# A change to a kernel

A Trainium2 kernel in Tile for eight cores. Each change is traced through the code before it is run; then its result is given, and at the end why.

## The inputs

From the reference program:

~~~python
D_MODEL = 1024
BATCH = 1
SEQ = 512
DEPTH = 2
MIX_W = 768
XATT_HEADS = 4
XATT_DH = 64
XATT_W = XATT_HEADS * XATT_DH
MEM_LEN = 256
CONV_K = 3
ML_HEADS = 6
ML_DH = MIX_W // ML_HEADS
CHUNK = 128
D_IN_CONV = 3 * MIX_W + XATT_W
D_IN_MLSTM = 4 * MIX_W + 2 * ML_HEADS + XATT_W
N_CONV = (DEPTH + 1) // 2
N_MLSTM = DEPTH // 2
N_EXPERTS = 32
N_GROUPS = 8
EXPERTS_PER_GROUP = N_EXPERTS // N_GROUPS
TOP_K = 2
D_FF = 512
MOE_BLOCK = 128
ALPHA = (2.0 * DEPTH) ** 0.25
BETA = (8.0 * DEPTH) ** -0.25
LN_EPS = 1e-5
kernel_name = "hybrid_conv_mlstm_xattn_moe_deepnorm"
_drawn_inputs = setup_float32
def setup_float32(seed: int = 0) -> dict:
    key = jax.random.key(0)
    ks = jax.random.split(key, 20)
    f32 = jnp.float32
    nrm = lambda k, s, sc: jax.random.normal(k, s, f32) * sc
    gate_i = nrm(ks[5], (N_MLSTM, ML_HEADS), 0.1)
    gate_f = jax.random.uniform(ks[6], (N_MLSTM, ML_HEADS), f32, 3.0, 6.0)
    return {
        "x": nrm(ks[0], (BATCH, SEQ, D_MODEL), 1.0),
        "mem": nrm(ks[1], (BATCH, MEM_LEN, D_MODEL), 1.0),
        "conv_w_in": nrm(ks[2], (N_CONV, D_MODEL, D_IN_CONV), D_MODEL ** -0.5),
        "conv_w": nrm(ks[3], (N_CONV, CONV_K, MIX_W), CONV_K ** -0.5),
        "mlstm_w_in": nrm(ks[4], (N_MLSTM, D_MODEL, D_IN_MLSTM), D_MODEL ** -0.5),
        "mlstm_gate_b": jnp.concatenate([gate_i, gate_f], axis=-1),
        "mlstm_norm_g": 1.0 + nrm(ks[7], (N_MLSTM, MIX_W), 0.02),
        "w_kv_mem": nrm(ks[8], (DEPTH, D_MODEL, 2 * XATT_W), D_MODEL ** -0.5),
        "w_out": nrm(ks[9], (DEPTH, MIX_W + XATT_W, D_MODEL), (MIX_W + XATT_W) ** -0.5 * BETA),
        "ln1_g": 1.0 + nrm(ks[10], (DEPTH, D_MODEL), 0.02),
        "ln1_b": nrm(ks[11], (DEPTH, D_MODEL), 0.02),
        "ln2_g": 1.0 + nrm(ks[12], (DEPTH, D_MODEL), 0.02),
        "ln2_b": nrm(ks[13], (DEPTH, D_MODEL), 0.02),
        "router_w": nrm(ks[14], (D_MODEL, N_EXPERTS), D_MODEL ** -0.5),
        "router_b": nrm(ks[15], (N_EXPERTS,), 0.01),
        "w_gate": nrm(ks[16], (DEPTH, N_EXPERTS, D_MODEL, D_FF), D_MODEL ** -0.5),
        "w_up": nrm(ks[17], (DEPTH, N_EXPERTS, D_MODEL, D_FF), D_MODEL ** -0.5),
        "w_down": nrm(ks[18], (DEPTH, N_EXPERTS, D_FF, D_MODEL), D_FF ** -0.5 * BETA),
    }
def setup_float32(seed=0):
    import zlib
    import numpy as np
    out = dict(_drawn_inputs(seed))
    spreads = {}
    factors = {'mlstm_norm_g': 3.743}
    for name, (base, spread) in spreads.items():
        noise = np.random.default_rng([zlib.crc32(name.encode()), seed]).standard_normal(out[name].shape)
        drawn = base * np.exp(spread * noise) if base else spread * noise
        out[name] = __import__('jax').numpy.asarray(drawn.astype(out[name].dtype))
    for name, factor in factors.items():
        out[name] = (out[name] * factor).astype(out[name].dtype)
    return out
def setup_inputs():
    return {k: jnp.asarray(v).astype(jnp.bfloat16) for k, v in setup_float32(0).items()}
~~~

## The kernel

This version passes the check below. Parts that the changes do not touch are left out, as marked.

~~~python
from concourse import bass, mybir
BF = mybir.dt.bfloat16
F32 = mybir.dt.float32
U32 = mybir.dt.uint32
ALU = mybir.AluOpType
ACTF = mybir.ActivationFunctionType
AX = mybir.AxisListType
ALPHA = 4.0 ** 0.25
EPS = 1e-5
GROUPS = [list(range(8))]
NEG = -1e30
def input_shard_spec():
# ... lines 13 to 18 left out
def kernel(tc, ins, outs):
# ... lines 20 to 22 left out
    V, S, G, T, SP = nc.vector, nc.scalar, nc.gpsimd, nc.tensor, nc.sync
    import contextlib
    with contextlib.ExitStack() as st, nc.allow_non_contiguous_dma(reason="head and column slices"):
        const = st.enter_context(tc.sbuf_pool(name="const", bufs=1))
        wpool = st.enter_context(tc.sbuf_pool(name="wexp", bufs=12))
        act = st.enter_context(tc.sbuf_pool(name="act", bufs=1))
        tmp = st.enter_context(tc.sbuf_pool(name="tmp", bufs=2))
        ps = st.enter_context(tc.psum_pool(name="ps", bufs=4))
        pt = st.enter_context(tc.psum_pool(name="pt", bufs=1))
        pacc = st.enter_context(tc.psum_pool(name="pacc", bufs=1))
        def mmps():
            return ps.tile([128, 512], F32, name="mm")
        xrow = act.tile([128, 4, 1024], BF, name="xrow", tag="xa8")
        xsrc = ins["x"][0].rearrange("(i p) d -> p i d", p=128)
        for i in range(4):
            (S if i % 2 else SP).dma_start(out=xrow[:, i], in_=xsrc[:, i])
        wc = act.tile([128, 8, 352], BF, name="wc", tag="wmix")
        cwi = ins["conv_w_in"][0]
        SP.dma_start(
            out=wc[:, :, 288:352],
            in_=cwi[:, bass.ds((pid // 2) * 64 + 2304, 64)].rearrange("(k p) f -> p k f", p=128),
        )
        wk = ins["w_kv_mem"]
        wkv0 = act.tile([128, 8, 96], BF, name="wkv0", tag="wif4")
        mrow = act.tile([128, 2, 1024], BF, name="mrow", tag="m4a")
        S.dma_start(out=mrow[:], in_=ins["mem"][0].rearrange("(i p) d -> p i d", p=128))
        SP.dma_start(out=wkv0[:, :, 0:64], in_=wk[0][:, bass.ds((pid // 2) * 64, 64)].rearrange("(k p) f -> p k f", p=128))
        SP.dma_start(out=wkv0[:, :, 64:96], in_=wk[0][:, bass.ds(pid * 32 + 256, 32)].rearrange("(k p) f -> p k f", p=128))
        for j in (1, 2, 0):
            SP.dma_start(
                out=wc[:, :, j * 96 : (j + 1) * 96],
                in_=cwi[:, bass.ds(pid * 96 + j * 768, 96)].rearrange("(k p) f -> p k f", p=128),
            )
        cwb = const.tile([96, 3], BF, name="cwb")
        SP.dma_start(out=cwb[:], in_=ins["conv_w"][0][:, bass.ds(pid * 96, 96)].rearrange("t p -> p t"))
        xz = const.tile([128, 512], BF, name="xz")
        for fh in range(2):
            SP.dma_start(out=xz[fh * 64 : fh * 64 + 64, :], in_=ins["x"][0][bass.ds(pid * 64, 64), fh * 512 : fh * 512 + 512])
        rwb = const.tile([128, 8, 32], BF, name="rwb")
# ... lines 62 to 76 stand in the diff
        G.memset(identf[:], 0.0)
        G.affine_select(out=identf[:], in_=identf[:], compare_op=ALU.not_equal, fill=1.0, base=0, pattern=[[-1, 128]], channel_multiplier=1)
        ident = const.tile([128, 128], BF, name="ident")
        V.tensor_copy(out=ident[:], in_=identf[:])
        ident2 = const.tile([128, 4, 64], BF, name="ident2")
        G.memset(ident2[:], 0.0)
        sumq = const.tile([128, 16], F32, name="sumq")
        V.tensor_reduce(out=sumq[:], in_=identf[:].rearrange("p (r q) -> p q r", r=8), axis=AX.X, op=ALU.add)
        for i in range(4):
            V.tensor_copy(out=ident2[:, i, 16 * i : 16 * i + 16], in_=sumq[:])
        ustrict = const.tile([128, 128], BF, name="ustrict")
        G.memset(ustrict[:], 1.0)
        G.affine_select(out=ustrict[:], in_=ustrict[:], compare_op=ALU.is_gt, fill=0.0, base=0, pattern=[[1, 128]], channel_multiplier=-1)
        onesb = const.tile([128, 128], BF, name="onesb")
# ... lines 91 to 97 stand in the diff
        V.tensor_copy(out=swapf[:, 0:64], in_=identf[:, 64:128])
        V.tensor_copy(out=swapf[:, 64:128], in_=identf[:, 0:64])
        aident = const.tile([128, 128], F32, name="aident")
        V.tensor_scalar(out=aident[:], in0=identf[:], scalar1=ALPHA, scalar2=None, op0=ALU.mult)
        iotap = const.tile([128, 64], F32, name="iotap")
        G.iota(iotap[:], pattern=[[1, 64]], base=10000, channel_multiplier=0, allow_small_or_imprecise_dtypes=True)
        thr = const.tile([128, 8], F32, name="thr")
# ... lines 105 to 114 stand in the diff
        G.memset(epsc[:], EPS)
        one1 = const.tile([1, 1], F32, name="one1")
        G.memset(one1[:], 1.0)
        hist = []
        def sync_dep(inst, on, why):
            if isinstance(on, list):
                for o in on:
                    sync_dep(inst, o, why)
                return
            tc.add_manual_dep(
                inst.ins, on.ins.name,
                mybir.DependencyInfo(mybir.DependencyClass.Sync, mybir.DependencyReason.DATA),
                reason=why,
            )
        def stream(pieces, after=None):
            for dst, src in pieces:
                i = SP.dma_start(out=dst, in_=src)
                if len(hist) >= 3:
                    sync_dep(i, hist[-3], "at most three streamed loads in flight")
                if after is not None:
                    sync_dep(i, after, "behind the exchange")
                hist.append(i)
        def expert_pieces(l):
            res, pieces = {}, []
            for e0 in (0, 2):
                for e, i in ((e0, 0), (e0, 1), (e0 + 1, 0), (e0 + 1, 1), (e0, 2), (e0 + 1, 2)):
                    t = wpool.tile([128, 4, 1024] if i == 2 else [128, 8, 512], BF, name="wx")
                    res[e, i] = t
                    src = ins[("w_gate", "w_up", "w_down")[i]][l, e].rearrange("(k p) f -> p k f", p=128)
                    n = 2 if i == 2 else 4
                    for h in range(2):
                        pieces.append((t[:, n * h : n * h + n], src[:, n * h : n * h + n]))
            return res, pieces
        def wout_pieces(l):
            t = act.tile([128, 8, 1024], BF, name="wout")
            w = ins["w_out"][l]
# ... lines 151 to 160 left out
        def transpose_block(dst, srcs, evac):
            p = pt.tile([128, 4, 128], BF, name="tr")
            for i, s in enumerate(srcs):
                T.transpose(p[:, i, :], s, ident[:])
            evac(out=dst, in_=p[:, 0 : len(srcs), :])
        def exchange(dst, src, stream=None, **kw):
            with tc.collective(replica_groups=GROUPS, shared_outs=[dst], sems=1, stream=stream) as cc:
# ... lines 168 to 177 left out
        def warm(n, after):
            p = mmps()
            for i in range(n):
                m = T.matmul(out=p[:], lhsT=ident[:], rhs=xz[:], start=True, stop=True, skip_group_check=True)
                if i == 0:
                    sync_dep(m, after, "not before the exchange")
        def layer_norm(z, g, b, name, first="b"):
            bs = tmp.tile([128, 6], F32, name="bs")
            V.bn_stats(out=bs[:], in_=z[:])
            sp = mmps()
            T.matmul(out=sp[:, 0:6], lhsT=identf[:], rhs=bs[:], start=True, stop=True)
            T.matmul(out=sp[:, 6:12], lhsT=swapf[:], rhs=bs[:], start=True, stop=True)
            mv = tmp.tile([128, 2], F32, name="mv")
            V.bn_aggr(out=mv[:], in_=sp[:, 0:12])
            ve = tmp.tile([128, 1], F32, name="ve")
            V.tensor_scalar(out=ve[:], in0=mv[:, 1:2], scalar1=EPS, scalar2=None, op0=ALU.add)
            rs = tmp.tile([128, 1], F32, name="rs")
            G.tensor_tensor(out=rs[:], in0=ve[:], in1=mhalf[:, 0:1], op=ALU.pow)
            t1 = tmp.tile([128, 512], F32, name="t1", tag="f512")
            V.scalar_tensor_tensor(out=t1[:], in0=z[:], scalar=mv[:, 0:1], in1=g[:], op0=ALU.subtract, op1=ALU.mult)
            xb = act.tile([128, 512], BF, name="xb")
            xf = None if first == "only b" else act.tile([128, 512], F32, name=name + "f", tag="xres")
            def scaled(o, lo, hi):
                return V.scalar_tensor_tensor(out=o[:, lo:hi], in0=t1[:, lo:hi], scalar=rs[:, 0:1], in1=b[:, lo:hi], op0=ALU.mult, op1=ALU.add)
            if first == "f":
                for h in (0, 256):
                    scaled(xf, h, h + 256)
                done = S.copy(out=xb[:], in_=xf[:])
            elif first == "b":
                done = scaled(xb, 0, 512)
                scaled(xf, 0, 512)
            else:
                for h in (0, 256):
                    done = scaled(xb, h, h + 256)
            return xf, xb, done
        def resid(xf, after=None):
# ... lines 214 to 218 left out
        def softmax_pT(q, kT, base, pT):
            for half in range(2):
                sc = mmps()
                for i in range(2):
                    t0 = (half * 2 + i) * 128
# ... lines 224 to 228 left out
                sm = tmp.tile([128, 2], F32, name="sm")
                p = tmp.tile([128, 2, 256], BF, name="p")
                for i in range(2):
                    S.activation(out=p[:, i], in_=sc[:, i * 256 : i * 256 + 256], func=ACTF.Exp, bias=nmx[:, i : i + 1], scale=0.125, accum_out=sm[:, i : i + 1])
                rc = tmp.tile([128, 2], F32, name="rc")
                V.reciprocal(out=rc[:], in_=sm[:])
                for i in range(2):
                    V.tensor_scalar(out=p[:, i], in0=p[:, i], scalar1=rc[:, i : i + 1], scalar2=None, op0=ALU.mult)
                tp = pt.tile([128, 4, 128], BF, name="tr")
                for m in range(2):
                    for i in range(2):
                        T.transpose(tp[:, m * 2 + i, :], p[:, i, m * 128 : m * 128 + 128], ident[:])
                V.tensor_copy(out=pT[:, :, half * 256 : half * 256 + 256], in_=tp[:].rearrange("p (m i) t -> p m (i t)", m=2))
        def out_proj(z, hall, w):
            for r in range(8):
                for fh in range(2):
                    T.matmul(out=z[fh * 64 : fh * 64 + 64, :], lhsT=hall[:, r, :], rhs=w[:, r, fh * 512 : fh * 512 + 512], start=False, stop=(r == 7), skip_group_check=True)
        def router(x1f):
            x1T = tmp.tile([128, 4, 128], F32, name="x1T", tag="f512")
            p = mmps()
            for c in range(4):
                T.transpose(p[:, c * 128 : c * 128 + 128], x1f[:, c * 128 : c * 128 + 128], identf[:])
            S.copy(out=x1T[:, 0:2].rearrange("p c t -> p (c t)"), in_=p[:, 0:256])
            V.tensor_copy(out=x1T[:, 2:4].rearrange("p c t -> p (c t)"), in_=p[:, 256:512])
            lg = mmps()
            for i, (c, fh) in enumerate((c, fh) for c in range(4) for fh in range(2)):
                T.matmul(out=lg[0:64, 0:32], lhsT=x1T[:, c, fh * 64 : fh * 64 + 64], rhs=rwf[:, fh * 4 + c, :], start=(i == 0), stop=(i == 7))
            sc = tmp.tile([64, 32], F32, name="sc")
            lgdone = S.activation(out=sc[:], in_=lg[0:64, 0:32], func=ACTF.Sigmoid)
            sel = tmp.tile([64, 8, 2, 2], F32, name="sel")
            self_ = sel[:].rearrange("p g a b -> p (g a b)")
            V.tensor_tensor(out=self_, in0=sc[:], in1=rbf[:], op=ALU.add)
            M = tmp.tile([64, 8, 2], F32, name="M")
            A = tmp.tile([64, 8, 2], F32, name="A")
            V.tensor_tensor(out=M[:], in0=sel[:, :, :, 0], in1=sel[:, :, :, 1], op=ALU.max)
            V.tensor_tensor(out=A[:], in0=sel[:, :, :, 0], in1=sel[:, :, :, 1], op=ALU.add)
            gs = tmp.tile([64, 8], F32, name="gs")
            ga = tmp.tile([64, 8], F32, name="ga")
            V.tensor_tensor(out=gs[:], in0=M[:, :, 0], in1=M[:, :, 1], op=ALU.add)
            V.tensor_tensor(out=ga[:], in0=A[:, :, 0], in1=A[:, :, 1], op=ALU.max)
            V.tensor_tensor(out=gs[:], in0=gs[:], in1=ga[:], op=ALU.max)
            mx8 = tmp.tile([64, 8], F32, name="mx8")
            ix8 = tmp.tile([64, 8], U32, name="ix8")
            V.max(out=mx8[:], in_=gs[:])
            V.max_index(out=ix8[:], in_max=mx8[:], in_values=gs[:])
            pen = tmp.tile([64, 8], F32, name="pen")
            V.tensor_tensor(out=pen[:], in0=iota[0:64, 0:8], in1=ix8[:, 0:1].to_broadcast([64, 8]), op=ALU.not_equal)
            V.scalar_tensor_tensor(
                out=sel[:].rearrange("p g a b -> p g (a b)"), in0=pen[:].unsqueeze(2).to_broadcast([64, 8, 4]), scalar=NEG,
                in1=sel[:].rearrange("p g a b -> p g (a b)"), op0=ALU.mult, op1=ALU.add,
            )
            mx8b = tmp.tile([64, 8], F32, name="mx8b")
            ix8b = tmp.tile([64, 8], U32, name="ix8b")
            V.max(out=mx8b[:], in_=self_)
            V.max_index(out=ix8b[:], in_max=mx8b[:], in_values=self_)
            oh = tmp.tile([64, 2, 32], F32, name="oh")
            V.tensor_tensor(out=oh[:], in0=iota[0:64, 0:32].unsqueeze(1).to_broadcast([64, 2, 32]), in1=ix8b[:, 0:2].unsqueeze(2).to_broadcast([64, 2, 32]), op=ALU.is_equal)
            gn = act.tile([64, 8, 2, 4], F32, name="gn")
            gdone = V.tensor_tensor(
                out=gn[:].rearrange("p g c e -> p c g e"), in0=oh[:].rearrange("p c (g e) -> p c g e", g=8),
                in1=sc[:].rearrange("p (g e) -> p g e", g=8).unsqueeze(1).to_broadcast([64, 2, 8, 4]), op=ALU.mult,
            )
            return gn, gdone, lgdone
        def moe(l, x1f, x1b, xdone, wts, ln2, pieces):
            xall = act.tile([128, 8, 512], BF, name="xall", tag="xa8")
            exchange(xall[:], x1b[:], repeat="R (g q) f -> S (R q) g f", sizes={"q": 16})
            stream(pieces[0], xdone)
            gn, gdone, lgdone = router(x1f)
            gall = act.tile([128, 4, 8], F32, name="gall")
# ... lines 298 to 304 stand in the diff
            V.tensor_scalar(out=memv, in0=g4[:], scalar1=0.0, scalar2=None, op0=ALU.is_gt)
            rp = mmps()
            T.matmul(out=rp[:, 0:16], lhsT=ustrict[:], rhs=memx[:, 12:28], start=True, stop=False)
            for s in range(1, 4):
                T.matmul(out=rp[:, 0:16], lhsT=onesb[:], rhs=memx[:, 12 - 4 * s : 28 - 4 * s], start=False, stop=(s == 3))
            for s in range(4):
                T.matmul(out=rp[:, 16:20], lhsT=onesb[:], rhs=memv[:, s], start=(s == 0), stop=(s == 3))
            rk = act.tile([128, 16], F32, name="rk")
            V.scalar_tensor_tensor(out=rk[:], in0=memx[:, 12:28], scalar=1e4, in1=rp[:, 0:16], op0=ALU.mult, op1=ALU.add)
            msc = act.tile([128, 8, 512], BF, name="msc", tag="ms8")
            rkv = rk[:].rearrange("p (s e) -> p s e", s=4)
            ghl = act.tile([128, 4, 4, 2], BF, name="ghl")
            def gates_prep():
                gsum = act.tile([128, 4], F32, name="gsum")
                V.tensor_reduce(out=gsum[:], in_=g4[:], axis=AX.X, op=ALU.add)
                V.tensor_scalar(out=gsum[:], in0=gsum[:], scalar1=1e-37, scalar2=None, op0=ALU.max)
                V.reciprocal(out=gsum[:], in_=gsum[:])
                V.tensor_tensor(out=g4[:], in0=g4[:], in1=gsum[:].unsqueeze(2).to_broadcast([128, 4, 4]), op=ALU.mult)
                V.tensor_copy(out=ghl[:, :, :, 0], in_=g4[:])
                V.tensor_tensor(out=ghl[:, :, :, 1], in0=g4[:], in1=ghl[:, :, :, 0], op=ALU.subtract)
                cm = act.tile([128, 1], F32, name="cm")
                V.tensor_reduce(out=cm[:], in_=rp[:, 16:20], axis=AX.X, op=ALU.max)
                ov = act.tile([128, 8], F32, name="ov")
                V.tensor_scalar(out=ov[:], in0=thr[:], scalar1=cm[:, 0:1], scalar2=None, op0=ALU.is_lt)
                V.tensor_reduce(out=cm[:], in_=ov[:], axis=AX.X, op=ALU.add)
# ... lines 330 to 332 left out
            def block(first, wget, after_sel=None):
                sel = act.tile([128, 4, 4, 64], BF, name="selm", tag="pT")
                for s in range(4):
                    V.tensor_tensor(out=sel[:, s], in0=iotap[:].unsqueeze(1).to_broadcast([128, 4, 64]), in1=rkv[:, s].unsqueeze(2).to_broadcast([128, 4, 64]), op=ALU.is_equal)
                selv = sel[:].rearrange("p s e t -> p s (e t)")
                xg = act.tile([128, 8, 256], BF, name="xg")
                for j in range(4):
                    xp = mmps()
                    for i in range(2):
                        k = 2 * j + i
                        fh, c = divmod(k, 4)
                        for s in range(4):
                            T.matmul(out=xp[:, i * 256 : i * 256 + 256], lhsT=xall[:, fh * 4 + s, c * 128 : c * 128 + 128], rhs=selv[:, s], start=(s == 0), stop=(s == 3))
                    (V.tensor_copy if j % 2 else S.copy)(out=xg[:, 2 * j : 2 * j + 2].rearrange("p c t -> p (c t)"), in_=xp[:])
                nb = after_sel() if after_sel else None
                gsl = act.tile([128, 2], F32, name="gsl")
                gp = mmps()
                for pr in range(2):
                    for a in range(2):
                        e = 2 * pr + a
                        for s in range(4):
                            T.matmul(out=gp[a * 64 : a * 64 + 64, pr * 2 : pr * 2 + 2], lhsT=sel[:, s, e], rhs=ghl[:, s, e], start=(s == 0), stop=(s == 3))
                V.tensor_reduce(out=gsl[:], in_=gp[:, 0:4].rearrange("p (r h) -> p r h", r=2), axis=AX.X, op=ALU.add)
                selT = act.tile([128, 2, 4, 128], BF, name="selT", tag="ut")
                for pr in range(2):
                    transpose_block(selT[:, pr], [selv[:, s, pr * 128 : pr * 128 + 128] for s in range(4)], V.tensor_copy)
                yb = act.tile([128, 2, 2, 512], BF, name="yb", tag="m4a")
                for pr in range(2):
                    hs = []
                    for a in range(2):
                        e = 2 * pr + a
                        gu = mmps()
                        for i in range(2):
                            w = wget(e, i)
                            for m in range(4):
                                for k in range(8):
                                    T.matmul(
# ... lines 370 to 377 left out
                    y = [pacc.tile([128, 512], F32, name="a1"), pacc.tile([128, 512], F32, name="a2")]
# ... lines 379 to 404 left out
            mdone = [None, None]
# ... lines 406 to 434 left out
        def col_proj(wcols, m, rhs):
            p = mmps()
            for k in range(8):
                T.matmul(out=p[0:m, :], lhsT=wcols(k), rhs=rhs(k), start=(k == 0), stop=(k == 7))
            return p
        x0 = lambda k: xT[:, k]
        hT = act.tile([128, 512], BF, name="hT")
        wout0, wo_p = wout_pieces(0)
        wts0, wx_p = expert_pieces(0)
        stream(wo_p + wx_p[:3])
        ln10 = ln_params("ln1_", 0)
        ln20 = ln_params("ln2_", 0)
        qp = col_proj(lambda k: wc[:, k, 288:352], 64, x0)
        q0 = act.tile([64, 512], BF, name="q0", tag="qT")
        qdone = S.copy(out=q0[:], in_=qp[0:64, :])
        memT = act.tile([128, 8, 256], BF, name="memT")
        for k in range(0, 8, 2):
            transpose_block(
                memT[:, k : k + 2].rearrange("p k (i t) -> p (k i) t", i=2),
                [mrow[:, i, kk * 128 : kk * 128 + 128] for kk in (k, k + 1) for i in range(2)],
                V.tensor_copy if k % 4 else S.copy,
            )
        def kv(wkv, kcols, vcols, name, after=None):
            kp = mmps()
            for k in range(8):
                m = T.matmul(out=kp[0:kcols, 0:256], lhsT=wkv[:, k, 0:kcols], rhs=memT[:, k], start=(k == 0), stop=(k == 7))
                if k == 0 and after is not None:
                    sync_dep(m, after, "in the shadow of the exchange")
            kT = act.tile([kcols, 256], BF, name="kT" + name)
            S.copy(out=kT[:], in_=kp[0:kcols, 0:256])
            v = act.tile([128, 2, vcols], BF, name="v" + name)
            vp = mmps()
            for mt in range(2):
                for k in range(8):
                    T.matmul(out=vp[:, mt * 128 : mt * 128 + vcols], lhsT=memT[:, k, mt * 128 : mt * 128 + 128], rhs=wkv[:, k, kcols : kcols + vcols], start=(k == 0), stop=(k == 7))
            for mt in range(2):
                V.tensor_copy(out=v[:, mt], in_=vp[:, mt * 128 : mt * 128 + vcols])
            return kT, v
        kT0, v0 = kv(wkv0, 64, 32, "0")
        pT = act.tile([128, 2, 512], BF, name="pT", tag="pT")
        softmax_pT(q0, kT0, 0, pT)
        cwf = const.tile([96, 3], F32, name="cwf")
        c0 = V.tensor_copy(out=cwf[:], in_=cwb[:])
        sync_dep(c0, qdone, "loaded late")
        cgp = col_proj(lambda k: wc[:, k, 96:192], 96, x0)
        cgs = tmp.tile([96, 512], F32, name="cgs", tag="f512")
        S.copy(out=cgs[:], in_=cgp[0:96, :])
        xip = col_proj(lambda k: wc[:, k, 192:288], 96, x0)
        u = act.tile([96, 514], F32, name="u", tag="ut")
        V.memset(u[:, 0:2], 0.0)
        udone = V.tensor_tensor(out=u[:, 2:514], in0=cgs[:], in1=xip[0:96, :], op=ALU.mult)
        cv = tmp.tile([96, 512], F32, name="cv", tag="f512")
        V.tensor_scalar(out=cv[:], in0=u[:, 0:512], scalar1=cwf[:, 0:1], scalar2=None, op0=ALU.mult)
        V.scalar_tensor_tensor(out=cv[:], in0=u[:, 1:513], scalar=cwf[:, 1:2], in1=cv[:], op0=ALU.mult, op1=ALU.add)
        V.scalar_tensor_tensor(out=cv[:], in0=u[:, 2:514], scalar=cwf[:, 2:3], in1=cv[:], op0=ALU.mult, op1=ALU.add)
        bgp = col_proj(lambda k: wc[:, k, 0:96], 96, x0)
        hconv = V.tensor_tensor(out=hT[0:96, :], in0=cv[:], in1=bgp[0:96, :], op=ALU.mult)
        op = mmps()
        for mt in range(2):
            T.matmul(out=op[0:32, :], lhsT=v0[:, mt], rhs=pT[:, mt], start=(mt == 0), stop=(mt == 1))
        hdone = [hconv, S.copy(out=hT[96:128, :], in_=op[0:32, :])]
        rwf = const.tile([128, 8, 32], F32, name="rwf")
        late = []
        late += [V.tensor_copy(out=rwf[:], in_=rwb[:])]
        rbf = const.tile([64, 32], F32, name="rbf")
        late += [V.tensor_copy(out=rbf[:], in_=rbb[:])]
        xzf = act.tile([128, 512], F32, name="xzf", tag="xres")
        late += [S.copy(out=xzf[:], in_=xz[:])]
        for i in late:
            sync_dep(i, udone, "loaded late")
        z = resid(xzf, hdone)
# ... lines 506 to 530 stand in the diff
            (wm[:, :, j * 128 : j * 128 + 128], mw[:, bass.ds(pid * 128 + (pid // 6) * 2316 if j == 0 else pid * 128 + j * 768, 128)].rearrange("(k p) f -> p k f", p=128))
            for j in range(4)
        ] + [
# ... lines 534 to 545 stand in the diff
        x2a = act.tile([128, 8, 512], BF, name="x2a", tag="xt8")
# ... lines 547 to 615 stand in the diff
            for i in range(4):
                for k in range(8):
                    for h in range(2):
                        T.matmul(
                            out=vp[h * 64 : h * 64 + 64, i * 128 : i * 128 + 128], lhsT=x2v[:, 2 * i + h, k % 4, k // 4, :],
# ... lines 621 to 665 stand in the diff
                if j % 2:
                    S.activation(out=hn[:, j], in_=hp[:, j], func=ACTF.Identity, scale=vv[:, j : j + 1], bias=nm[:, j : j + 1])
                else:
                    V.tensor_scalar(out=hn[:, j], in0=hp[:, j], scalar1=mv[:, j, 0:1], scalar2=vv[:, j : j + 1], op0=ALU.subtract, op1=ALU.mult)
                T.transpose(tp[:, j, :], hn[:, j], ident[:])
            for h in (0, 256):
                V.scalar_tensor_tensor(
                    out=hT1[:, h : h + 256], in0=tp[:].rearrange("p i t -> p (i t)")[:, h : h + 256], scalar=ngh[:, 0:1],
# ... lines 674 to 679 stand in the diff
            for hd in range(2):
                pT1 = act.tile([128, 2, 512], BF, name="pT", tag="pT")
                softmax_pT(q1, kT1, hd * 64, pT1)
                op = mmps()
                for mt in range(2):
                    T.matmul(out=op[0:64, :], lhsT=v1[:, mt, hd * 64 : hd * 64 + 64], rhs=pT1[:, mt], start=(mt == 0), stop=(mt == 1))
                S.copy(out=hT1[hd * 64 : hd * 64 + 64, :], in_=op[0:64, :])
        with tc.If(pid < 6) as cmp:
            mlstm()
        with cmp.Else():
            xattn()
        hall1 = act.tile([128, 8, 64], BF, name="hall")
# ... lines 692 to 702 stand in the diff
        for h in range(2):
            for fh in range(2):
                c = fh * 512 + h * 256
                (SP if fh else S).dma_start(out=ov[:, :, c : c + 256], in_=fins[h][fh * 64 : fh * 64 + 64])
~~~

## The check

Each version is built for the chip and then run in the instruction-level simulator with its race detector on. The run must end, and the outputs must be finite and agree with the reference within bounds. A version can fail by a data race, a semaphore race, a deadlock, NaN or inf, wrong values, a read of memory that it has not written, or a refusal by the build. The simulator fills memory that was never written with NaN and refuses most reads of bytes that still belong to an earlier tile. Tile gives a tile its slot at its first write; tiles of one tag take their slots in the order in which the code first writes them, while other ready work may be reordered; a deadlock over slots is found when the kernel is built.

## Change 1, to the kernel above

~~~diff
--- before.py
+++ after.py
@@ -62,15 +62,17 @@
         SP.dma_start(out=rwb[:], in_=ins["router_w"].rearrange("(k p) e -> p k e", p=128))
         rbb = const.tile([64, 32], BF, name="rbb")
         SP.dma_start(out=rbb[:], in_=ins["router_b"].rearrange("(o e) -> o e", o=1).to_broadcast([64, 32]))
-        def ln_params(n, l):
+        def ln_params(n, l, after=None):
             r = []
             for sfx in "gb":
                 t = tmp.tile([128, 512], BF, name="ln" + sfx)
                 for fh in range(2):
-                    SP.dma_start(
+                    i = SP.dma_start(
                         out=t[fh * 64 : fh * 64 + 64, :],
                         in_=ins[n + sfx][l : l + 1, fh * 512 : fh * 512 + 512].to_broadcast([64, 512]),
                     )
+                    if after is not None:
+                        sync_dep(i, after, "behind the exchange")
                 r.append(t)
             return r
         identf = const.tile([128, 128], F32, name="identf")
@@ -91,7 +93,7 @@
         G.memset(onesb[:], 1.0)
         cmask = const.tile([128, 4, 128], BF, name="cmask")
         G.memset(cmask[:], 0.0)
-        G.affine_select(out=cmask[:], in_=cmask[:], compare_op=ALU.is_ge, fill=NEG, base=0, pattern=[[0, 4], [1, 128]], channel_multiplier=-1)
+        G.affine_select(out=cmask[:], in_=cmask[:], compare_op=ALU.is_ge, fill=-NEG, base=0, pattern=[[0, 4], [1, 128]], channel_multiplier=-1)
         iota = const.tile([128, 128], F32, name="iota")
         G.iota(iota[:], pattern=[[1, 128]], base=0, channel_multiplier=0, allow_small_or_imprecise_dtypes=True)
         swapf = const.tile([128, 128], F32, name="swapf")
@@ -105,10 +107,16 @@
         G.iota(thr[:], pattern=[[64, 8]], base=64, channel_multiplier=0, allow_small_or_imprecise_dtypes=True)
         memx = const.tile([128, 28], BF, name="memx")
         G.memset(memx[:], 0.0)
-        nsel = const.tile([4, 4, 128], F32, name="nsel")
-        V.tensor_scalar(out=nsel[:], in0=identf[0:4, 0:4].unsqueeze(2).to_broadcast([4, 4, 128]), scalar1=-1.0, scalar2=None, op0=ALU.mult)
-        su4 = const.tile([4, 4], F32, name="su4")
-        V.tensor_copy(out=su4[:], in_=ustrict[0:4, 0:4])
+        nsel = const.tile([128, 4, 128], F32, name="nsel")
+        V.tensor_copy(out=nsel[:], in_=identf[:, 0:128:32].unsqueeze(2).to_broadcast([128, 4, 128]))
+        su4 = const.tile([128, 128], F32, name="su4")
+        G.memset(su4[:], 1.0)
+        G.affine_select(out=su4[:], in_=su4[:], compare_op=ALU.is_ge, fill=0.0, base=-32, pattern=[[1, 128]], channel_multiplier=-1)
+        rm = const.tile([128, 1], F32, name="rm")
+        V.tensor_reduce(out=rm[:], in_=identf[:, 0:128:32], axis=AX.X, op=ALU.add)
+        V.tensor_scalar(out=su4[:], in0=su4[:], scalar1=rm[:, 0:1], scalar2=None, op0=ALU.mult)
+        negc = const.tile([128, 1], F32, name="negc")
+        G.memset(negc[:], NEG)
         mhalf = const.tile([128, 4], F32, name="mhalf")
         G.memset(mhalf[:], -0.5)
         epsc = const.tile([128, 1], F32, name="epsc")
@@ -298,7 +306,7 @@
             exchange(gall[:], gn[:].rearrange("p g c e -> p (g c e)"), stream="gates", rearrange="R (s q) (S e) -> S (R q) s e", sizes={"q": 16, "S": 8})
             stream(pieces[1], gdone)
             z2 = resid(x1f, lgdone)
-            warm(10, lgdone)
+            warm(6, lgdone)
             g4 = act.tile([128, 4, 4], F32, name="g4")
             V.tensor_tensor(out=g4[:], in0=gall[:, :, 0:4], in1=gall[:, :, 4:8], op=ALU.add)
             memv = memx[:, 12:28].rearrange("p (s e) -> p s e", s=4)
@@ -506,25 +514,11 @@
         hall = act.tile([128, 8, 64], BF, name="hall")
         exchange(hall[:], hT[:], rearrange="R p (S t) -> S p R t", sizes={"S": 8})
         stream(wx_p[3:7], hdone)
-        warm(6, hdone)
+        warm(2, hdone)
+        out_proj(z, hall, wout0)
+        x1f, x1b, xdone = layer_norm(z, *ln10, "x1", "f")
         h6 = pid % 6
         mw = ins["mlstm_w_in"][0]
-        wif = act.tile([128, 8, 2], BF, name="wif")
-        for i in range(2):
-            SP.dma_start(out=wif[:, :, i : i + 1], in_=mw[:, bass.ds(h6 + 3072 + 6 * i, 1)].rearrange("(k p) f -> p k f", p=128))
-        wif4 = act.tile([128, 8, 4 * 36], BF, name="wif4", tag="wif4")
-        G.memset(wif4[:], 0.0)
-        gbb = const.tile([36, 1], BF, name="gbb")
-        G.memset(gbb[:], 0.0)
-        gb = ins["mlstm_gate_b"]
-        SP.dma_start(out=gbb[0:4, :], in_=gb[:, bass.ds(h6, 1)].to_broadcast([4, 1]))
-        SP.dma_start(out=gbb[32:36, :], in_=gb[:, bass.ds(h6 + 6, 1)].to_broadcast([4, 1]))
-        gbf = const.tile([36, 1], F32, name="gbf")
-        ngb = const.tile([128, 1], BF, name="ngb")
-        SP.dma_start(out=ngb[:], in_=ins["mlstm_norm_g"][:, bass.ds(h6 * 128, 128)].rearrange("o d -> d o"))
-        ngh = const.tile([128, 1], F32, name="ngh")
-        out_proj(z, hall, wout0)
-        x1f, x1b, xdone = layer_norm(z, *ln10, "x1", "f")
         wm = act.tile([128, 8, 512], BF, name="wm", tag="wmix")
         wkv1 = act.tile([128, 8, 256], BF, name="wkv1")
         wm_p = [
@@ -534,12 +528,26 @@
             (wkv1[:, :, j * 128 : j * 128 + 128], wk[1][:, bass.ds((pid % 2) * 128 + j * 256, 128)].rearrange("(k p) f -> p k f", p=128))
             for j in range(2)
         ]
-        mdone, (x2f, x2b, xdone) = moe(0, x1f, x1b, xdone, wts0, ln20, (wx_p[7:10], wx_p[10:]))
-        stream(wm_p, mdone)
+        mdone, (x2f, x2b, xdone) = moe(0, x1f, x1b, xdone, wts0, ln20, (wx_p[7:8], wx_p[8:]))
+        small = []
+        wif = act.tile([128, 8, 2], BF, name="wif")
+        for i in range(2):
+            small.append(SP.dma_start(out=wif[:, :, i : i + 1], in_=mw[:, bass.ds(h6 + 3072 + 6 * i, 1)].rearrange("(k p) f -> p k f", p=128)))
+        wif4 = act.tile([128, 8, 64], BF, name="wif4", tag="wif4")
+        G.memset(wif4[:], 0.0)
+        gbb = const.tile([128, 2], BF, name="gbb")
+        for i in range(2):
+            small.append(SP.dma_start(out=gbb[:, i : i + 1], in_=ins["mlstm_gate_b"][:, bass.ds(h6 + 6 * i, 1)].to_broadcast([128, 1])))
+        gbf = const.tile([128, 2], F32, name="gbf")
+        ngb = const.tile([128, 1], BF, name="ngb")
+        small.append(SP.dma_start(out=ngb[:], in_=ins["mlstm_norm_g"][:, bass.ds(h6 * 128, 128)].rearrange("o d -> d o")))
+        ngh = const.tile([128, 1], F32, name="ngh")
+        for i in small:
+            sync_dep(i, mdone, "behind the exchange")
+        stream(wm_p[:3], mdone)
         wout1, wo_p = wout_pieces(1)
         wts1, wx_p = expert_pieces(1)
-        ln11 = ln_params("ln1_", 1)
-        ln21 = ln_params("ln2_", 1)
+        ln11 = ln_params("ln1_", 1, mdone)
         tdone = []
         x2T = act.tile([128, 4, 128], BF, name="x2T")
         transpose_block(x2T[:], [x2b[:, c * 128 : c * 128 + 128] for c in range(4)], lambda **kw: tdone.append(S.copy(**kw)))
@@ -547,69 +555,71 @@
         exchange(x2a[:], x2T[:].rearrange("p c t -> p (c t)"), repeat="R p n -> S p R n")
         x2v = x2a[:].rearrange("p r (c f t) -> p r c f t", c=4, f=2)
         xr = lambda k: x2v[:, :, k % 4, k // 4, :]
-        gcast = []
-        gcast.append(V.tensor_copy(out=wif4[:, :, 0:112:37], in_=wif[:, :, 0:1].to_broadcast([128, 8, 4])))
-        gcast.append(V.tensor_copy(out=wif4[:, :, 32:144:37], in_=wif[:, :, 1:2].to_broadcast([128, 8, 4])))
-        gcast.append(V.tensor_copy(out=gbf[:], in_=gbb[:]))
-        gcast.append(V.tensor_copy(out=ngh[:], in_=ngb[:]))
+        gcast = [
+            V.tensor_copy(out=wif4[:, :, 0:1], in_=wif[:, :, 0:1]),
+            V.tensor_copy(out=wif4[:, :, 32:33], in_=wif[:, :, 1:2]),
+            V.tensor_copy(out=gbf[:], in_=gbb[:]),
+            V.tensor_copy(out=ngh[:], in_=ngb[:]),
+        ]
         for i in gcast:
             sync_dep(i, tdone, "in the shadow of the exchange")
         z = resid(x2f, tdone)
-        kT1, v1 = kv(wkv1, 128, 128, "1", tdone)
-        stream(wo_p + wx_p[:9], tdone)
+        warm(12, tdone)
+        ln21 = ln_params("ln2_", 1, tdone)
+        stream(wm_p[3:] + wo_p + wx_p[:8], tdone)
         hT1 = act.tile([128, 512], BF, name="hT")
         def mlstm():
             S.preload_act_table_set("natural_log_exp_and_others")
             gp = mmps()
-            n = 0
-            for i in range(4):
+            for g in range(2):
                 for k in range(8):
-                    T.matmul(
-                        out=gp[0:36, 0:128], lhsT=wif4[:, k, i * 36 : i * 36 + 36],
-                        rhs=x2v[:, 2 * i : 2 * i + 2, k % 4, k // 4, :], start=(n == 0), stop=(n == 31),
-                    )
-                    n += 1
-            rows = act.tile([4, 6, 128], F32, name="rows", tag="xg")
-            absf, minf, B, a, rl, mB = (rows[:, i] for i in range(6))
-            S.activation(out=absf, in_=gp[32:36, 0:128], func=ACTF.Abs, bias=gbf[32:36, :])
-            V.tensor_scalar(out=minf, in0=gp[32:36, 0:128], scalar1=gbf[32:36, :], scalar2=0.0, op0=ALU.add, op1=ALU.min)
+                    for i in range(4):
+                        T.matmul(
+                            out=gp[32 * i : 32 * i + 32, g * 128 : g * 128 + 128], lhsT=wif4[:, k, g * 32 : g * 32 + 32],
+                            rhs=x2v[:, 2 * i : 2 * i + 2, k % 4, k // 4, :], start=(k == 0), stop=(k == 7), skip_group_check=True,
+                        )
+            rows = act.tile([128, 4, 128], F32, name="rows", tag="xg")
+            absf, minf, B, a = (rows[:, i] for i in range(4))
+            S.activation(out=absf, in_=gp[:, 128:256], func=ACTF.Abs, bias=gbf[:, 1:2])
+            V.tensor_scalar(out=minf, in0=gp[:, 128:256], scalar1=gbf[:, 1:2], scalar2=0.0, op0=ALU.add, op1=ALU.min)
             S.activation(out=absf, in_=absf, func=ACTF.Exp, scale=-1.0)
             S.activation(out=absf, in_=absf, func=ACTF.Ln, bias=1.0)
             V.tensor_tensor_scan(out=B, data0=minf, data1=absf, initial=0.0, op0=ALU.add, op1=ALU.subtract)
             sm = mmps()
-            T.matmul(out=sm[0:4, 0:1], lhsT=su4[:], rhs=rows[:, 2, 127:128], start=True, stop=True)
-            off = tmp.tile([4, 2], F32, name="off")
-            V.tensor_copy(out=off[:, 0:1], in_=sm[0:4, 0:1])
+            T.matmul(out=sm[:, 0:1], lhsT=su4[:], rhs=rows[:, 2, 127:128], start=True, stop=True)
+            off = tmp.tile([128, 1], F32, name="off")
+            V.tensor_copy(out=off[:], in_=sm[:, 0:1])
             V.tensor_scalar(out=B, in0=B, scalar1=off[:, 0:1], scalar2=None, op0=ALU.add)
-            V.scalar_tensor_tensor(out=a, in0=gp[0:4, 0:128], scalar=gbf[0:4, :], in1=B, op0=ALU.add, op1=ALU.subtract)
-            T.transpose(sm[:, 8:12], a, identf[0:4, 0:4])
+            V.scalar_tensor_tensor(out=a, in0=gp[:, 0:128], scalar=gbf[:, 0:1], in1=B, op0=ALU.add, op1=ALU.subtract)
+            ab = pacc.tile([128, 512], F32, name="a1")
+            for i in range(4):
+                T.matmul(out=ab[:, i * 128 : i * 128 + 128], lhsT=nsel[:, i], rhs=a, start=True, stop=True)
+            r = act.tile([128, 512], F32, name="r", tag="ut")
+            V.tensor_tensor_scan(out=r[:], data0=ab[:], data1=negc[:].to_broadcast([128, 512]), initial=NEG, op0=ALU.max, op1=ALU.max)
+            T.transpose(sm[:, 128:256], a, identf[:])
+            T.transpose(sm[:, 256:384], B, identf[:])
             acol = act.tile([128, 4], F32, name="acol")
-            V.tensor_tensor_scan(out=rl, data0=a, data1=a, initial=NEG, op0=ALU.max, op1=ALU.max)
-            T.matmul(out=sm[0:1, 16:20], lhsT=rows[:, 4, 127:128], rhs=identf[0:4, 0:4], start=True, stop=True)
-            V.tensor_copy(out=acol[:], in_=sm[:, 8:12])
-            pm = act.tile([1, 4], F32, name="pm")
-            V.memset(pm[:], NEG)
-            bm = tmp.tile([1, 4], F32, name="bm")
-            V.tensor_copy(out=bm[:], in_=sm[0:1, 16:20])
-            V.tensor_tensor_scan(out=pm[:, 1:4], data0=bm[:, 0:3], data1=bm[:, 0:3], initial=NEG, op0=ALU.max, op1=ALU.max)
-            T.matmul(out=sm[0:4, 24:25], lhsT=pm[:], rhs=one1[:], start=True, stop=True)
-            V.tensor_copy(out=off[:, 1:2], in_=sm[0:4, 24:25])
-            V.tensor_scalar(out=rl, in0=rl, scalar1=off[:, 1:2], scalar2=None, op0=ALU.max)
-            nr = pacc.tile([128, 512], F32, name="a1")
-            for i in range(4):
-                T.matmul(out=nr[:, i * 128 : i * 128 + 128], lhsT=nsel[:, i], rhs=rl, start=True, stop=True)
-            V.tensor_tensor(out=mB, in0=rl, in1=B, op=ALU.add)
-            T.transpose(sm[:, 32:36], mB, identf[0:4, 0:4])
-            em = act.tile([128, 4], F32, name="em")
-            S.activation(out=em[:], in_=sm[:, 32:36], func=ACTF.Exp, scale=-1.0)
-            nrd = act.tile([128, 512], F32, name="nrd", tag="ut")
-            V.tensor_tensor(out=nrd[:], in0=nr[:], in1=cmask[:].rearrange("p i t -> p (i t)"), op=ALU.add)
+            S.copy(out=acol[:], in_=sm[:, 128:256:32])
+            wide = act.tile([128, 3, 512], F32, name="wide", tag="ms8")
+            og, nrd, scr = (wide[:, i] for i in range(3))
+            V.tensor_tensor(out=nrd, in0=r[:], in1=cmask[:].rearrange("p i t -> p (i t)"), op=ALU.add)
             qp = col_proj(lambda k: wm[:, k, 0:128], 128, xr)
             qT = act.tile([128, 512], BF, name="qT", tag="qT")
             S.copy(out=qT[:], in_=qp[:])
             kp = col_proj(lambda k: wm[:, k, 128:256], 128, xr)
             kT = act.tile([128, 512], BF, name="kTm")
             S.activation(out=kT[:], in_=kp[:], func=ACTF.Copy, scale=128.0 ** -0.5)
+            gtile = act.tile([128, 4, 512], BF, name="gtile", tag="m4a")
+            gts = [gtile[:, i] for i in range(4)]
+            for i in range(4):
+                t0 = i * 128
+                E = tmp.tile([128, 512], F32, name="E", tag="f512")
+                S.activation(out=E[:, t0 : t0 + 128], in_=nrd[:, t0 : t0 + 128], func=ACTF.Exp, scale=-1.0, bias=acol[:, i : i + 1])
+                if i < 3:
+                    S.activation(out=E[:, t0 + 128 : 512], in_=r[:, t0 + 128 : 512], func=ACTF.Exp, scale=-1.0, bias=acol[:, i : i + 1])
+                sp_ = mmps()
+                T.matmul(out=sp_[:, t0:512], lhsT=kT[:, t0 : t0 + 128], rhs=qT[:, t0:512], start=True, stop=True)
+                V.tensor_tensor(out=gts[i][:, t0:512], in0=E[:, t0:512], in1=sp_[:, t0:512], op=ALU.mult)
             va = act.tile([128, 4, 132], BF, name="va")
             V.memset(va[:, :, 128:129], 1.0)
             vp = mmps()
@@ -621,45 +631,39 @@
                             rhs=wm[:, k, 256:384], start=(k == 0), stop=(k == 7), skip_group_check=True,
                         )
             V.tensor_copy(out=va[:, :, 0:128], in_=vp[:].rearrange("p (i d) -> p i d", i=4))
-            gtile = act.tile([128, 4, 512], BF, name="gtile", tag="m4a")
-            gts = [gtile[:, i] for i in range(4)]
-            for i in range(4):
-                t0 = i * 128
-                E = tmp.tile([128, 512], F32, name="E", tag="f512")
-                S.activation(out=E[:, t0 : t0 + 128], in_=nrd[:, t0 : t0 + 128], func=ACTF.Exp, bias=acol[:, i : i + 1])
-                if i < 3:
-                    S.activation(out=E[:, t0 + 128 : 512], in_=nr[:, t0 + 128 : 512], func=ACTF.Exp, bias=acol[:, i : i + 1])
-                sp_ = mmps()
-                T.matmul(out=sp_[:, t0:512], lhsT=kT[:, t0 : t0 + 128], rhs=qT[:, t0:512], start=True, stop=True)
-                V.tensor_tensor(out=gts[i][:, t0:512], in0=E[:, t0:512], in1=sp_[:, t0:512], op=ALU.mult)
-            ogp = col_proj(lambda k: wm[:, k, 384:512], 128, xr)
-            og = act.tile([128, 512], F32, name="og", tag="ms8")
-            S.activation(out=og[:], in_=ogp[:], func=ACTF.Tanh, scale=0.5)
-            G.tensor_scalar(out=og[:], in0=og[:], scalar1=0.5, scalar2=0.5, op0=ALU.mult, op1=ALU.add)
+            dp = mmps()
             hp = pacc.tile([128, 4, 128], F32, name="a2")
-            dp = mmps()
             for j in range(4):
                 for i in range(j + 1):
                     g = gts[i][:, j * 128 : j * 128 + 128]
                     T.matmul(out=dp[:, j : j + 1], lhsT=g, rhs=va[:, i, 128:129], start=(i == 0), stop=(i == j))
-                    T.matmul(out=hp[:, j], lhsT=g, rhs=va[:, i, 0:128], start=(i == 0), stop=(i == j))
+                    hlast = T.matmul(out=hp[:, j], lhsT=g, rhs=va[:, i, 0:128], start=(i == 0), stop=(i == j))
+            V.tensor_tensor(
+                out=scr.rearrange("p (i t) -> p i t", i=4), in0=r[:].rearrange("p (i t) -> p i t", i=4),
+                in1=identf[:].unsqueeze(1).to_broadcast([128, 4, 128]), op=ALU.mult,
+            )
+            em = act.tile([128, 4], F32, name="em")
+            V.tensor_reduce(out=em[:], in_=scr.rearrange("p (i t) -> p i t", i=4), axis=AX.X, op=ALU.add)
+            V.tensor_tensor(out=em[:], in0=em[:], in1=sm[:, 256:384:32], op=ALU.add)
+            S.activation(out=em[:], in_=em[:], func=ACTF.Exp, scale=-1.0)
+            D = act.tile([128, 4], F32, name="rd4")
+            V.scalar_tensor_tensor(out=D[:], in0=dp[:, 0:4], scalar=-1.0, in1=em[:], op0=ALU.mult, op1=ALU.max)
+            V.tensor_tensor(out=D[:], in0=D[:], in1=dp[:, 0:4], op=ALU.max)
+            V.scalar_tensor_tensor(out=D[:], in0=D[:], scalar=EPS, in1=D[:], op0=ALU.mult, op1=ALU.mult)
             bs = act.tile([128, 4, 6], F32, name="bs4")
             mv = act.tile([128, 4, 2], F32, name="mv4")
             for j in range(4):
                 V.bn_stats(out=bs[:, j], in_=hp[:, j])
                 V.bn_aggr(out=mv[:, j], in_=bs[:, j])
-            rd = act.tile([128, 4], F32, name="rd4")
-            V.scalar_tensor_tensor(out=rd[:], in0=dp[:, 0:4], scalar=-1.0, in1=em[:], op0=ALU.mult, op1=ALU.max)
-            V.tensor_tensor(out=rd[:], in0=rd[:], in1=dp[:, 0:4], op=ALU.max)
-            V.reciprocal(out=rd[:], in_=rd[:])
             vv = act.tile([128, 4], F32, name="vv4")
-            V.tensor_tensor(out=vv[:], in0=mv[:, :, 1], in1=rd[:], op=ALU.mult)
-            V.tensor_tensor(out=vv[:], in0=vv[:], in1=rd[:], op=ALU.mult)
-            V.tensor_scalar(out=vv[:], in0=vv[:], scalar1=EPS, scalar2=None, op0=ALU.add)
+            V.tensor_tensor(out=vv[:], in0=mv[:, :, 1], in1=D[:], op=ALU.add)
             G.tensor_tensor(out=vv[:], in0=vv[:], in1=mhalf[:], op=ALU.pow)
-            V.tensor_tensor(out=vv[:], in0=vv[:], in1=rd[:], op=ALU.mult)
             nm = act.tile([128, 4], F32, name="nm4")
             V.scalar_tensor_tensor(out=nm[:], in0=mv[:, :, 0], scalar=-1.0, in1=vv[:], op0=ALU.mult, op1=ALU.mult)
+            ogp = col_proj(lambda k: wm[:, k, 384:512], 128, xr)
+            S.activation(out=og, in_=ogp[:], func=ACTF.Tanh, scale=0.5)
+            G.tensor_scalar(out=og, in0=og, scalar1=0.5, scalar2=0.5, op0=ALU.mult, op1=ALU.add)
+            warm(6, hlast)
             hn = act.tile([128, 4, 128], BF, name="hn", tag="vT")
             tp = pt.tile([128, 4, 128], BF, name="tr")
             for j in range(4):
@@ -674,6 +678,7 @@
                     in1=og[:, h : h + 256], op0=ALU.mult, op1=ALU.mult,
                 )
         def xattn():
+            kT1, v1 = kv(wkv1, 128, 128, "1")
             qp = col_proj(lambda k: wm[:, k, 0:128], 128, xr)
             q1 = act.tile([128, 512], BF, name="qT", tag="qT")
             S.copy(out=q1[:], in_=qp[:])
@@ -692,11 +697,11 @@
         hprobe = tmp.tile([128, 1], BF, name="hprobe")
         hdone = V.tensor_copy(out=hprobe[:], in_=hT1[:, 511:512])
         exchange(hall1[:], hT1[:], rearrange="R p (S t) -> S p R t", sizes={"S": 8})
-        stream(wx_p[9:13], hdone)
-        warm(5, hdone)
+        stream(wx_p[8:12], hdone)
+        warm(3, hdone)
         out_proj(z, hall1, wout1)
         x1f, x1b, xdone = layer_norm(z, *ln11, "x1", "f")
-        _, (x2f, x2b, xdone) = moe(1, x1f, x1b, xdone, wts1, ln21, (wx_p[13:15], wx_p[15:]))
+        _, (x2f, x2b, xdone) = moe(1, x1f, x1b, xdone, wts1, ln21, ([], wx_p[12:]))
         fins = [act.tile([128, 8, 256], BF, name="fin%d" % h, tag=("xa8", "ms8")[h]) for h in range(2)]
         exchange2([f[:] for f in fins], [x2b[:, 0:256], x2b[:, 256:512]], repeat="R p f -> S p R f")
         ov = out[0].rearrange("(r j) f -> j r f", r=8)
~~~

### Trace

1. Hunks in order.
 - `ln_params` gains `after`, a Sync edge on each of its SP loads.
 - `cmask` fill becomes `-NEG` = +1e30.
 - `nsel` becomes [128,4,128], `su4` [128,128]; `rm` and `negc` are new.
 - `warm` counts change, each on one "mm" PSUM tile.
 - The gate loads (`wif`, `wif4`, `gbb`, `ngb`) move behind `moe(0)`; `wif4` is [128,8,64], `gbb`/`gbf` [128,2].
 - Stream slices change; `ln11`/`ln21` get edges; `kv(wkv1…)` moves into `xattn`.
 - `mlstm` is rewritten: gates on partitions 0, 32, 64, 96; `rows` (tag xg), `ab` (a1), `r` (ut), `wide` (ms8), `gtile` earlier, `sm` longer lived, `D` instead of `rd`, a `warm(6, hlast)`.
 - Layer 1 stream slices and `warm(3, hdone)`.

2. Does the sign of the mask match its use? The select keeps 0 where t - s >= 0 and fills +1e30 elsewhere. `nrd = r + cmask`, then `func=ACTF.Exp, scale=-1.0, bias=acol`. A masked cell is exp(-1e30 - r + a) = 0, finite in; an allowed one is exp(a_s - r_t). The old code had -r + (-1e30) with scale 1. The sign flips in both places and closes.

3. Gate projection. For g=0, k=0, i=0 the output is `gp[0:32, 0:128]` with lhsT `wif4[:, 0, 0:32]`; i=3 writes partitions 96:128. A middle trip, g=0, k=4, adds to the four quadrants; the last, g=1, k=7, i=3, writes `gp[96:128, 128:256]`. Does a start at g=1 destroy g=0? On the Trainium skill's PSUM page, a first matmul clears the bits of bank × written quadrants and leaves data; g=0 has had its k=7 by then and nothing accumulates there again. The four quadrants are independent groups. Start partition 96 is among the column tile positions 0/32/64/96 that the TensorE page lists. 16 trips per quadrant cover two halves of 8 k each. Legal.

4. Who writes all columns of `wif4`? `G.memset(wif4[:], 0.0)` covers 64; copies fill column 0 (input gate, offset 3072) and 32 (forget gate, 3078). So row 32i of `gp` holds chunk i and the other 31 rows hold 0, written. `gbb` is broadcast to 128 rows in both columns before `gbf` copies it, column 0 input, column 1 forget. Every row of `rows` is finite, so zero weights in later matmuls do not multiply NaN. The tag's earlier holder `wkv0` was last read in `kv(wkv0…)`, long before; 1024 bytes fit its 1536.

5. Prefix offset. `su4` keeps 1 where q - p - 32 >= 0, times `rm[p]`, which is 1 at p = 0, 32, 64, 96. `sm[m,0]` = sum over p of su4[p,m]·B[p,127]. m=0: nothing; m=64: p=0 and 32; m=96: p=0, 32, 64. That is the strict prefix of chunks. `identf[:, 0:128:32]` has four columns, matching the reduce to [128,1]. `sm[:,0:1]` is copied to `off` before `B` is shifted.

6. Running maximum. `nsel[p,i,m]` is 1 at p = 32i, so `ab[m, i*128+t] = a[32i, t]` on all m: 512 columns, one 2 KiB bank. The four starts in one bank are single-matmul groups, so cleared bits cost nothing. The scan gives max(ab, state), then max with NEG: the global running max, replicated on every partition. Its inputs are one PSUM tensor and one SBUF broadcast, so the rule of one PSUM input holds. The old two-level maximum equals this.

7. `acol` reads `sm[:, 128:256:32]`: columns 0, 32, 64, 96 of aᵀ, four chunks. `sm[:, 256:384:32]` is Bᵀ likewise. Both transposes write whole 128-column ranges first. The diagonal: `scr = r * identf` per chunk, summed, leaves r at t = p for chunk i; plus Bᵀ gives old `mB`; exp(-mB) is `em`.

8. Does the longer life of `sm` jam the "mm" slots? With four: gp, sm, qp, kp are first written in that order; gp is freed once `a` exists, qp and kp by their copies. `sp_` 0 to 3 and `vp` go through the slots other than sm's. `dp` then occupies one, and of the PSUM tiles `em`, `D` need only sm and dp. If the unseen `resid` takes none of these four, sm and dp leave two for `ogp`, then for `warm`. A strict rotation would hand `sp_` of i=1 the slot of sm; but Tile allocates from the free slots, so it need not wait for sm.

9. Is any unwritten part of `gts` or `E` read? i=0 writes 0:512, i=1 128:512, i=3 384:512; for i=3 the second Exp is skipped and `E[:, 384:512]` is complete. The readers use i <= j, column j*128 >= i*128. `wide` slices: `nrd` and `scr` are written whole before reads, `og` whole by Tanh. `og[:, h : h + 256]` is now a slice of an access pattern, equally valid. 6 KiB fits the 8 KiB of `msc` under ms8.

10. Normalisation. Old: rd/sqrt(var·rd² + EPS). New: `D·EPS·D + var`, power -0.5 = 1/sqrt(var + EPS·D²), with D = max(|dp|, em) = 1/rd. Equal. `nm = -mean·vv` follows. The GpSimd power operates on SBUF `vv` and `mhalf`, no PSUM. D is positive because em is, and em stays modest since m_t is at least the input gate preactivation at t.

11. Streams. Layer 0 pieces: [:3], [3:7], [7:8], [8:], covering 24. Layer 1: [:8], [8:12], [], [12:], covering 24; an empty list just loops zero times. `wm_p[:3]` plus `wm_p[3:]` covers all six, so `wm` column block 3 and `wkv1` are loaded before their readers by tracked dependencies. The 12 `wx` slots are reused only after `moe(0)`.

12. Could SP stall on an edge that needs a later SP instruction? SP order is gate loads (mdone), wm, ln11 (mdone), ln21 (tdone), the rest (tdone). mdone and tdone come out of `moe(0)`, whose weights were all queued earlier. ln11 and ln21 take slots of ln10 and ln20, both last read inside or before `moe(0)`. `small` holds only DMAs, and `mdone` was already given to `stream` as a list. No loop. The body of `exchange` is left out, but its order relative to these edges needs nothing from them.

13. `kv` in `xattn`: `kT1` and `v1` are local there and used only there; `memT` has one tile and stays live. `warm(6, hlast)` lies in the same branch as `hlast`, an earlier matmul, so its edge is satisfiable; it writes a fresh mm tile that nobody reads.

14. Space: `nsel` keeps its per-partition bytes (2048), `su4` grows by 496, the scalars by tens of bytes, while the wif4 tag shrinks from 2304 to 1536. No net growth.

15. No fault stands. The riskiest new access is the strided use of quadrant rows through `nsel` and `sm`, closed by `G.memset(wif4[:], 0.0)` with 32-column weights filling every row of `gp`; the longest-lived resource is `sm`, closed by free-slot allocation. The forecast is a pass.

Verdict before the run: it passes the check (chance of passing: 86 in 100).

### Result

The version passed the check.

## Why change 1 passed

A near version read memory that it had not written, or went out of bounds:

~~~text
concourse.bass_interp.WorkerFailure: Worker process crashed during simulation: 1 (exit code 1), 2 (exit code 1), 3 (exit code 1), 4 (exit code 1), 5 (exit code 1), 6 (exit code 1), 7 (exit code 1), 8 (exit code 1)
Worker 1 raised RuntimeError: Attempt to read data for sbuf tensor wkv1_490 (id: 84) accessed memory that's uninitialized
(The other workers' errors are in this exception's `raised`, and on stderr.)
~~~

From that version to this one:

~~~diff
--- before.py
+++ after.py
@@ -565,5 +565,5 @@
             sync_dep(i, tdone, "in the shadow of the exchange")
         z = resid(x2f, tdone)
-        kT1, v1 = kv(wkv1, 128, 128, "1", tdone)
+        warm(12, tdone)
         ln21 = ln_params("ln2_", 1, tdone)
         stream(wm_p[3:] + wo_p + wx_p[:8], tdone)
@@ -572,6 +572,6 @@
             S.preload_act_table_set("natural_log_exp_and_others")
             gp = mmps()
-            for k in range(8):
-                for g in range(2):
+            for g in range(2):
+                for k in range(8):
                     for i in range(4):
                         T.matmul(
@@ -679,4 +679,5 @@
                 )
         def xattn():
+            kT1, v1 = kv(wkv1, 128, 128, "1")
             qp = col_proj(lambda k: wm[:, k, 0:128], 128, xr)
             q1 = act.tile([128, 512], BF, name="qT", tag="qT")
~~~

The riskiest place is where `wkv1` is first read. Its columns are filled only by the two pieces `wkv1[:, :, j * 128 : j * 128 + 128]`, the last two of `wm_p`. The change streams `wm_p[:3]` early and the rest in `stream(wm_p[3:] + wo_p + wx_p[:8], tdone)`. A reader written above that line finds bytes that nothing has written yet, and here Tile draws a reader's dependency on a write only where that write is already traced.

The near version did this: it kept `kT1, v1 = kv(wkv1, 128, 128, "1", tdone)` above that stream call, and all eight workers crashed, worker 1 naming `wkv1_490` and "uninitialized". The passing version puts `warm(12, tdone)` there and calls `kv(wkv1, 128, 128, "1")` inside `xattn`, which runs after both loads have been issued; the reads then wait for them. The rule comes from the message and the code.

The other line-level difference, `for g in range(2)` outside `for k in range(8)`, closes a second risk. With k outside, g=1's start at k=0 clears the written bits of the bank in the quadrant holding g=0's open sum (the Trainium skill, PSUM), so g=0's k=1 would overwrite k=0's product. No run shows that fault alone: not run.

On a chip. No chip run of this version is shown, and a pass in the simulator leaves that open.

The trace in hindsight. The forecast was right. Step 11 decided it, with the write of `wkv1` before its readers, and step 13 placed `kv` in `xattn`; step 3 closed the group order. Step 11's reason, "by tracked dependencies", is thin: it never sets the position of `stream(wm_p[3:]` against the reader, the fact on which the near version failed. Step 12 is wrong in one clause: `tdone` does not come out of `moe(0)`; it is filled by the `S.copy` that evacuates the transpose of `x2b` after `moe(0)` has been traced. Its conclusion is unaffected, since that copy needs no later SP load. Step 14 holds: the old `wif4` tile is 8·144·2 = 2304 bytes and the tag now holds 1536, set by `wkv0`; `nsel` keeps its 2048, and `su4` grows from 16 to 512, so the 496 and the few scalars stay below the 768 saved. Step 8 rests on a guess about `resid` and slot choice; the pass settles that no slot deadlock arises.

To carry over. When part of a load list is deferred to a later call, check that every reader of the deferred buffers is written below that call, since a read traced before its load has no write to wait for.
